# Mixed attention layer: stick-breaking and banded softmax units with split-precision projections

A Trainium2 kernel in raw Bass, and a series of changes to it. Each change is traced through the code, then its result is given.

The tensor engine projects 56 weight tiles into PSUM banks 0 to 2, each in four pieces that the scalar and vector engines split into high and low parts, counted by `hi_made`, `lo_made`, `piece_used`, `proj_done` and `proj_out`. Between the projections, six units run `stick_breaking` and ten run `band`, as software pipelines over the tensor, vector and scalar engines, with GpSimd keeping running sums for the first kind. Score banks rotate from step to step, as do the transpose banks of the width-two `band` units, and attention values gather in bank 7, which the vector engine gates and empties in `mix`, three times per pair. Counting semaphores order every reuse of a bank or buffer, and each engine's own program order fixes how far it can run ahead. An output projection and a normalisation follow once all 16 pairs are mixed.

## The inputs

The reference program's inputs, by name, type and shape:

~~~text
x_prompt: float32 [1, 1024, 2048]
x_sample: float32 [1, 32, 2048]
cache_a_k: float32 [1, 1, 512, 12, 64]
cache_a_v: float32 [1, 1, 512, 12, 64]
cache_b_k: float32 [1, 1, 128, 4, 64]
cache_b_v: float32 [1, 1, 128, 4, 64]
cache_c_k: float32 [1, 1, 512, 8, 64]
cache_c_v: float32 [1, 1, 512, 8, 64]
norm_pre: float32 [1, 2048]
norm_post: float32 [1, 2048]
w_in: float32 [1, 2048, 7168]
w_out: float32 [1, 2048, 2048]
attn_sinks: float32 [1, 12]
rel_bias: float32 [1, 8, 257]
~~~

## The kernel

This version passes the check below. Parts that the changes do not touch are left out, as marked.

~~~python
from contextlib import ExitStack
import concourse.bass as bass
import numpy as np
from concourse import mybir
F32, F32R, BF16 = mybir.dt.float32, mybir.dt.float32r, mybir.dt.bfloat16
ALU, ACT, AX = mybir.AluOpType, mybir.ActivationFunctionType, mybir.AxisListType
P = 128
D = 2048
KT = D // P
SEQ, DEC, PAST = 1024, 32, 512
TOK = SEQ + DEC
GROUPS = 3
GN = TOK // GROUPS
DH = 64
CHUNK = 64
H_A, H_B, H_BKV, H_C = 12, 12, 4, 8
W_A, W_B, KV_B, W_C = H_A * DH, H_B * DH, H_BKV * DH, H_C * DH
NA, NB, NC = H_A // 2, H_BKV // 2, H_C // 2
REP = H_B // H_BKV
WINDOW, CLIP = 128, 128
EPS = 1e-6
SCALE = DH ** -0.5
NEG = -1e30
E_CAP = 2.0 ** 60
A_Q, A_K, A_V, A_G = 0, W_A, 2 * W_A, 3 * W_A
B_Q = 4 * W_A
B_K, B_V, B_G = B_Q + W_B, B_Q + W_B + KV_B, B_Q + W_B + 2 * KV_B
C_Q = B_G + W_B
C_K, C_V, C_G = C_Q + W_C, C_Q + 2 * W_C, C_Q + 3 * W_C
PIECE = 512
RING = 4
TILES = 4 * NA + (2 + 2 * REP) * NB + 4 * NC
PAIRS = NA + REP * NB + NC
TT = SEQ // P
TR = 7
GATE_PARTS = 8
BQ = 4 * P
def a_steps():
    steps = []
    for j in range(SEQ // BQ):
        for h in range(2):
            for pos, i in enumerate(range(4 * j + 3, -1, -1)):
                steps.append((j, h, i, max(0, P * (i - 4 * j)), pos))
    return steps
A_STEPS = a_steps()
NSTEP_A = len(A_STEPS) + 2
LAST = [i == 0 for _, _, i, _, _ in A_STEPS]
R_BEFORE = [sum(not x for x in LAST[:t]) for t in range(len(LAST) + 1)]
BAND = [(m, h) for m in range(TT + 1) for h in range(2)]
NSTEP_B = len(BAND)
ENDS_A, ENDS_B = (7, 23, 25), (7, 15, 17)
def build(nc, x_prompt, x_sample, cache_a_k, cache_a_v, cache_b_k, cache_b_v, cache_c_k, cache_c_v,
# ... lines 53 to 55 left out
    with ctx:
        def sb(name, shape, dt=F32):
            return ctx.enter_context(nc.sbuf_tensor(name, shape, dt))
        def sem(name):
            return ctx.enter_context(nc.semaphore(name))
# ... lines 61 to 69 left out
        def cut(n):
            at[0] += n
            return arena[:, at[0] - n:at[0]]
# ... lines 73 to 76 left out
        vc = cut(4 * P).rearrange("p (b c) -> p b c", b=4)
        kcT = cut(4 * P)
        work0 = at[0]
        work = cut(4608)
        k_nat = work[:, 0:9 * P].rearrange("p (b c) -> p b c", b=9)
        e_buf = [work[:, 512 * i:512 * i + 512] for i in (0, 1)]
        sp_buf = [work[:, 512 * i:512 * i + 512] for i in (2, 3, 8)]
        r_buf = [work[:, 512 * i:512 * i + 512] for i in (4, 5)]
        wt_buf = [work[:, 512 * i:512 * i + 512] for i in (6, 7)]
        s_buf = [work[:, 640 * i:640 * i + 640] for i in (0, 1, 2)]
        pT_buf = [work[:, 640 * i:640 * i + 640] for i in (3, 4)]
        bias = work[:, 3200:4480].rearrange("p (h c) -> p h c", h=2)
        x_t = [arena[:, 1152 + D * i:1152 + D * i + D] for i in range(3)]
# ... lines 90 to 109 left out
        ext = arena[0:H_C, 10400 + 2 * P + 8:10400 + 2 * P + 8 + 384]
        ps = ctx.enter_context(nc.psum_tensor("ps", [P, 8 * 512], F32))
        def bank(b, n=512, r=P, c=0):
            return ps[0:r, 512 * b + c:512 * b + c + n]
        X = 3
        O_BANK = 7
        Z_BANKS = (3, 4, 5, 6, 0, 1)
        mixed_d = nc.dram_tensor("mixed_scratch", (D, TOK), F32, kind="Internal").ap()
        ext_d = nc.dram_tensor("rel_ext", (H_C, 384), F32, kind="Internal")
        toep_d = nc.dram_tensor("rel_toeplitz", (H_C, P, 2 * P), F32, kind="Internal").ap()
        x_in = [sem(f"x_in{i}") for i in range(3)]
        gain_in = sem("gain_in")
        x_sq, x_var, x_std, x_rstd, x_norm = (sem(n) for n in ("x_sq", "x_var", "x_std", "x_rstd", "x_norm"))
# ... lines 123 to 147 left out
        CONSTS = 9
        passed = {e.engine: sem(f"passed_{n}") for n, e in (("pe", nc.tensor), ("dve", nc.vector), ("pool", nc.gpsimd))}
        def a_tile(i, n):
            return 4 * i + n
        def b_tile(b, n):
            return 4 * NA + (2 + 2 * REP) * b + n
        def c_tile(c, n):
            return 4 * NA + (2 + 2 * REP) * NB + 4 * c + n
        def stored(kind, i, r=0):
            if kind == "a":
                return 16 * i + 1
            if kind == "b":
                return 16 * NA + 32 * (REP * i + r) + 1
            return 16 * NA + 32 * REP * NB + 16 * i + 1
        MIX_ALL = 16 * NA + 32 * REP * NB + 16 * NC + 1
        PARTS = (("a", NA), ("b", NB), ("c", NC))
        def numbers(kind, i):
            if kind == "a":
                return 4 * i, i, i
            if kind == "b":
                return b_tile(i, 0), NA + REP * i, NA + i
            return c_tile(i, 0), NA + REP * NB + i, NA + NB + i
        TOKSETS = ((0, 1, 2, 3), (4, 5, 6, 7, 8))
        NCH = D // PIECE
        END_PIECES, LAST_PIECES = 2, 4
        P3 = 4 * TILES
        def out_count(chunks):
            return sum(len(TOKSETS[c // NCH]) for c in range(chunks))
        def score_bank(nb, t):
            return (X + t % 4, 4) if nb == 2 else (X + 2 * (t % 2), 2)
        def turned(nb, t, n, r=P, c=0):
            return bank(t % 2 if nb == 2 else 0, n, r, c)
        block = ctx.enter_context(nc.Block())
        def wait_apart(eng, s, value):
            eng.wait_ge(s, value)
            eng.sem_inc(passed[eng.engine], 1)
        @block.sync
        def _(sp):
            def cols(T, base, halves=None):
                for q in range(4):
# ... lines 188 to 190 left out
                    if halves is None:
                        sp.dma_start(dst, w_in_v[:, 4 * q:4 * q + 4, bass.ds(base, P)]).then_inc(raw_in[q], 16)
                    else:
                        for s, b in enumerate(halves):
                            sp.dma_start(dst[:, :, 64 * s:64 * s + 64],
                                         w_in_v[:, 4 * q:4 * q + 4, bass.ds(b, 64)]).then_inc(raw_in[q], 8 * 2)
            def caches(kind, i):
# ... lines 198 to 202 left out
                for cache, dst, s in ((ck, kc, kc_in), (cv, vc, vc_in)):
                    src = cache[0, 0].rearrange("(b p) h d -> p b (h d)", p=P)
                    sp.dma_start(dst[:, 0:nb, :], src[:, :, bass.ds(P * i, P)]).then_inc(s, 16)
            def store(kind, i, which):
                kvn = numbers(kind, i)[2]
# ... lines 208 to 217 left out
            def store_mixed(pair, rows):
                sp.wait_ge(mix_made, 3 * pair + 4)
                n = P // len(rows)
                for s, row in enumerate(rows):
                    sp.dma_start(mixed_d[bass.ds(row, n), :], oT[n * s:n * s + n, :]).then_inc(mix_stored, 16)
# ... lines 223 to 251 left out
            for b in range(NB):
# ... lines 253 to 274 left out
                store_mixed(pair, [W_A + DH * h0, W_A + DH * (h0 + REP)])
            def unit_c(c, nxt):
                caches("c", c)
                cols(c_tile(c, 1), C_V + P * c)
                cols(c_tile(c, 2), C_Q + P * c)
                for s in (0, 1):
                    sp.dma_start(bias[:, s, 3 * P:5 * P], toep_d[bass.ds(2 * c + s, 1)].rearrange("o q k -> (o q) k")).then_inc(bias_in, 16)
                cols(c_tile(c, 3), C_G + P * c)
                store("c", c, 0)
                if nxt:
                    cols(c_tile(c + 1, 0), C_K + P * c + P)
                else:
                    for k in range(RING):
                        out_piece(0, 0, k)
                store("c", c, 1)
                if not nxt:
                    sp.wait_ge(proj_done, 3 * TILES)
                    sp.wait_ge(mix_stored, MIX_ALL - 16)
                    for j in range(4):
                        mixed_load(4 * j, min(4 * j + 4, KT - 1), mixed_in[j])
                store_mixed(NA + REP * NB + c, [W_A + W_B + P * c])
            def out_piece(g, n, k):
                pc = P3 + KT * NCH * g + KT * n + k
                sp.wait_ge(lo_made, pc - 3)
                sp.dma_start(w_raw[:, k % RING, :], w_out_v[:, k, bass.ds(PIECE * n, PIECE)]).then_inc(raw_in[k % RING], 16)
            def mixed_load(k0, k1, s):
                sp.dma_start(act_lo[:, k0:k1, :].bitcast(F32),
                             mixed_d[P * k0:P * k1, :].rearrange("(k p) t -> p k t", p=P)).then_inc(s, 16)
# ... lines 303 to 308 left out
            def gain_chunk(g, n):
                if not (g == 0 and n < 2):
                    sp.wait_ge(y_out, out_count(NCH * g + n - 1))
                sp.dma_start(post_gain[n % 2], norm_post[0, PIECE * n:PIECE * n + PIECE].partition_broadcast(P)).then_inc(post_in[n % 2], 16)
# ... lines 313 to 341 left out
        def _(pe):
            mm = nc.tensor.matmul
            def wait_for(s, value, apart):
                if apart:
                    wait_apart(pe, s, value)
                else:
                    pe.wait_ge(s, value)
# ... lines 349 to 359 left out
            def product(g, q):
# ... lines 361 to 367 left out
                return last
            def project(T):
                for q in range(4):
                    pe.wait_ge(lo_made, 4 * T + q + 1)
                    for g in range(GROUPS):
                        if q == 0:
                            pe.wait_ge(proj_out, 3 * T + g + 1)
                        last = product(g, q)
                        if q == 3:
                            last.then_inc(proj_done, 1)
                    if q < 3:
                        last.then_inc(piece_used, 1)
            def first_project(g):
                pe.wait_ge(x_lo, 4 * (3 * g + 3))
                pe.wait_ge(proj_out, g + 1)
                for q in range(4):
                    pe.wait_ge(lo_made, q + 1)
# ... lines 385 to 407 left out
            def turn_cache(kvn, nb):
                pe.wait_ge(kc_in, 16 * (kvn + 1))
                for n in range(nb):
                    last = nc.tensor.transpose(bank(X + 3, P, P, P * n), kc[:, n, :], ident[:, :])
                last.then_inc(tr_done, 1)
            def stick_breaking(i, T, pair, kvn):
                pe.wait_ge(proj_out, 3 * (T + 2) + 6)
                pe.wait_ge(tr_out, TR * kvn + TR)
                base = NSTEP_A * i
                def scores(t):
                    zb = Z_BANKS[t % 6]
                    if t == Z_BANKS.index(0):
                        pe.wait_ge(proj_out, 3 * (T + 3) + 6)
                    if t >= 6:
                        pe.wait_ge(w_ready, base + t - 5)
                    if t < len(A_STEPS):
                        j, h, kt, c0, _ = A_STEPS[t]
                        hp = slice(DH * h, DH * h + DH)
                        last = mm(bank(zb, BQ - c0, P, c0), kT[hp, P * kt:P * kt + P], qT[hp, BQ * j + c0:BQ * j + BQ],
                                  start=True, stop=False, skip_group_check=True)
                        if kt >= 4 * j:
                            last = mm(bank(zb, P, P, c0), ident_b[:, :], mask_b[:, :], start=False, stop=False,
                                      skip_group_check=True)
                    else:
                        h = t - len(A_STEPS)
                        hp = slice(DH * h, DH * h + DH)
                        for blk in range(5):
                            keys = kcT[hp, P * blk:P * blk + P] if blk < 4 else kT[hp, SEQ:SEQ + P]
                            mm(bank(zb, DEC, P, DEC * blk), keys, qT[hp, SEQ:TOK], start=(blk == 0), stop=False,
                               skip_group_check=True)
                        last = mm(bank(zb, DEC, P, DEC * 4), ident_b[:, :], mask_b[:, 0:DEC],
                                  start=False, stop=False, skip_group_check=True)
                    last.then_inc(z_ready, 1)
                def suffix(t):
                    zb = Z_BANKS[t % 6]
                    pe.wait_ge(sp_ready, base + t + 1)
                    sp_t = sp_buf[t % 3]
                    if t < len(A_STEPS):
                        j, h, kt, c0, pos = A_STEPS[t]
                        last = mm(bank(zb, BQ - c0, P, c0), neg_tri[:, :], sp_t[:, c0:BQ], start=False, stop=(pos == 0),
                                  skip_group_check=True)
                        if pos:
                            pe.wait_ge(r_ready, R_BEFORE[-1] * i + R_BEFORE[t])
                            c1 = A_STEPS[t - 1][3]
                            last = mm(bank(zb, BQ - c1, P, c1), neg_ones[:, :], r_buf[pos % 2][:, c1:BQ],
                                      start=False, stop=True, skip_group_check=True)
                    else:
                        mm(bank(zb, 5 * DEC), neg_tri[:, :], sp_t[:, 0:5 * DEC], start=False, stop=False,
                           skip_group_check=True)
                        for blk in range(1, 5):
                            later = sp_t[:, DEC * blk:DEC * blk + DEC].unsqueeze(1).broadcast_to([P, blk, DEC])
                            last = mm(bank(zb, DEC * blk), neg_ones[:, :], later, start=False, stop=(blk == 4),
                                      skip_group_check=True)
                    last.then_inc(t_done, 1)
                def values(t):
                    pe.wait_ge(w_ready, base + t + 1)
                    wt = wt_buf[t % 2]
                    if t in (0, 8, 24):
                        pe.wait_ge(mix_made, 3 * pair + (0, 8, 24).index(t) + 1)
                    if t < len(A_STEPS):
                        j, h, kt, c0, pos = A_STEPS[t]
                        hp = slice(DH * h, DH * h + DH)
                        last = mm(ps[hp, 512 * O_BANK + c0:512 * O_BANK + BQ], v_nat[:, kt, hp], wt[:, c0:BQ],
                                  start=(pos == 0), stop=(kt == 0), skip_group_check=True)
                    else:
                        h = t - len(A_STEPS)
                        hp = slice(DH * h, DH * h + DH)
                        for blk in range(5):
                            rows = P if blk < 4 else DEC
                            v = vc[:, blk, hp] if blk < 4 else v_nat[0:DEC, 8, hp]
                            last = mm(ps[hp, 512 * O_BANK:512 * O_BANK + DEC], v, wt[0:rows, DEC * blk:DEC * blk + DEC],
                                      start=(blk == 0), stop=(blk == 4), skip_group_check=True)
                    last.then_inc(o_done if t in ENDS_A else pv_done, 1)
                pe.wait_ge(vc_in, 16 * (kvn + 1))
                for t in range(NSTEP_A + 4):
                    if t < NSTEP_A:
                        scores(t)
                    if 0 <= t - 3 < NSTEP_A:
                        suffix(t - 3)
                    if 0 <= t - 4:
                        values(t - 4)
            def band(n, nb, T, pair, kvn):
                pe.wait_ge(proj_out, 3 * T + 6)
                pe.wait_ge(tr_out, TR * kvn + TR)
                pe.wait_ge(vc_in, 16 * (kvn + 1))
                pe.wait_ge(proj_out, 3 * T + 9)
                base = NSTEP_B * n
                nc_keys = P if nb == 2 else 4 * P
                def keys_of(m):
                    return P * min(m + 1, nb)
                def scores(t):
                    m, h = BAND[t]
                    hp = slice(DH * h, DH * h + DH)
                    sb_, before = score_bank(nb, t)
                    if t >= before:
                        wait_for(s_biased, base + t - before + 1, m == TT)
                    if m < TT:
                        nk = keys_of(m)
                        k0 = P * (m + 1) - nk
                        for c in range(0, nk, 512):
                            w = min(512, nk - c)
                            last = mm(bank(sb_, w, P, c), qT[hp, P * m:P * m + P], kT[hp, k0 + c:k0 + c + w],
                                      start=True, stop=True, skip_group_check=True)
                    else:
                        mm(bank(sb_, nc_keys, DEC), qT[hp, SEQ:TOK], kcT[hp, 0:nc_keys], start=True, stop=True,
                           skip_group_check=True)
                        last = mm(bank(sb_, DEC, DEC, nc_keys), qT[hp, SEQ:TOK], kT[hp, SEQ:TOK],
                                  start=(nc_keys == 512), stop=True, skip_group_check=True)
                    last.then_inc(s_ready, 1)
                def turn_p(t):
                    m, h = BAND[t]
                    before = 2 if nb == 2 else 1
                    if t >= before:
                        pe.wait_ge(pt_out, base + t - before + 1)
                    wait_for(p_normed, base + t + 1, m == TT)
                    s = s_buf[t % 3]
                    if m < TT:
                        for c in range(keys_of(m) // P):
                            last = nc.tensor.transpose(turned(nb, t, P, P, P * c), s[:, P * c:P * c + P], ident[:, :])
                    else:
                        for c in range(nc_keys // P):
                            nc.tensor.transpose(turned(nb, t, DEC, P, DEC * c), s[0:DEC, P * c:P * c + P], ident[0:DEC, 0:DEC])
                        c = nc_keys // P
                        last = nc.tensor.transpose(turned(nb, t, DEC, DEC, DEC * c), s[0:DEC, nc_keys:nc_keys + DEC],
                                                   ident[0:DEC, 0:DEC])
                    last.then_inc(pt_done, 1)
                def values(t):
                    m, h = BAND[t]
                    hp = slice(DH * h, DH * h + DH)
                    pe.wait_ge(pt_out, base + t + 1)
                    if t in (0, 8, 16):
                        pe.wait_ge(mix_made, 3 * pair + t // 8 + 1)
                    pT = pT_buf[t % 2]
                    if m < TT:
                        nk = keys_of(m) // P
                        out = ps[hp, 512 * O_BANK + P * (m % 4):512 * O_BANK + P * (m % 4) + P]
                        for c in range(nk):
                            last = mm(out, v_nat[:, m + 1 - nk + c, hp], pT[:, P * c:P * c + P],
                                      start=(c == 0), stop=(c == nk - 1), skip_group_check=True)
                    else:
                        out = ps[hp, 512 * O_BANK:512 * O_BANK + DEC]
                        for c in range(nc_keys // P):
                            mm(out, vc[:, c, hp], pT[:, DEC * c:DEC * c + DEC], start=(c == 0), stop=False,
                               skip_group_check=True)
                        c = nc_keys // P
                        last = mm(out, v_nat[0:DEC, 8, hp], pT[0:DEC, DEC * c:DEC * c + DEC], start=False, stop=True,
                                  skip_group_check=True)
                    last.then_inc(o_done if t in ENDS_B else bpv_done, 1)
                pe.wait_ge(proj_out, 3 * T + 9)
                for t in range(NSTEP_B + 4):
                    if t < NSTEP_B:
                        scores(t)
                    if 0 <= t - 2 < NSTEP_B:
                        turn_p(t - 2)
                    if 0 <= t - 4:
                        values(t - 4)
            def key_values(kind, T, kvn):
                project(T + 1)
                pe.wait_ge(proj_out, 3 * T + 6)
                turn_rows(kT, kvn, 0)
                turn_cache(kvn, 1 if kind == "b" else 4)
                project(T + 2)
                pe.wait_ge(proj_out, 3 * (T + 1) + 6)
                turn_rows(oT, kvn, 4)
                project(T + 3)
            with pe.Fori(0, NA) as i:
                T, pair, kvn = numbers("a", i)
                key_values("a", T, kvn)
                stick_breaking(i, T, pair, kvn)
                project(T + 4)
            with pe.Fori(0, NB) as b:
                T, pair, kvn = numbers("b", b)
                key_values("b", T, kvn)
                for r in range(REP):
                    if r:
                        project(T + 2 + 2 * r)
                        project(T + 3 + 2 * r)
                    band(REP * b + r, 2, T + 2 + 2 * r, pair + r, kvn)
                project(T + 2 + 2 * REP)
            def unit_c(c):
                T, pair, kvn = numbers("c", c)
                key_values("c", T, kvn)
                band(REP * NB + c, 5, T + 2, pair, kvn)
            with pe.Fori(0, NC - 1) as c:
                unit_c(c)
                project(4 * NA + (2 + 2 * REP) * NB + 4 * c + 4)
            unit_c(NC - 1)
            pe.wait_ge(mix_made, 3 * PAIRS + 1)
            def out_chunk(g, n, first, last_chunk=False):
                toks = TOKSETS[g]
                ends = LAST_PIECES if last_chunk else END_PIECES
                by_piece = [(k, j) for k in range(KT - ends) for j in range(len(toks))]
                by_tile = [(k, j) for j in range(len(toks)) for k in range(KT - ends, KT)]
                for k, j in by_piece + by_tile:
                    if j == 0:
                        if first:
                            pe.wait_ge(mx_lo, k + 1)
                        pe.wait_ge(lo_made, P3 + KT * (NCH * g + n) + k + 1)
                    if k == 0 and not first:
                        before = (0, NCH * len(TOKSETS[0]))[g] + len(toks) * n + j - len(toks) + 1
                        if g == 1 and isinstance(n, int) and n == 0:
                            before = min(j + 1, len(TOKSETS[0])) + (NCH - 1) * len(TOKSETS[0])
                        pe.wait_ge(y_out, before)
                    th = act_hi_t[:, TOK * k + P * toks[j]:TOK * k + P * toks[j] + P]
                    tl = act_lo_t[:, TOK * k + P * toks[j]:TOK * k + P * toks[j] + P]
                    mm(bank(j), th, w_hi[:, k % RING, :], start=(k == 0), stop=False)
                    mm(bank(j), th, w_lo[:, k % RING, :], start=False, stop=False)
                    last = mm(bank(j), tl, w_hi[:, k % RING, :], start=False, stop=(k == KT - 1))
                    if k == KT - 1:
                        last.then_inc(y_done, 1)
                    elif j == len(toks) - 1:
                        last.then_inc(piece_used, 1)
# ... lines 620 to 627 left out
        def _(act):
            fn = nc.scalar.activation
            def x_std_of(t):
                rows = P if t < TT else DEC
                act.wait_ge(x_in[t % 3], 16 * (t // 3 + 1))
                fn(squares_x[0:rows, :], x_t[t % 3][0:rows, :], ACT.Square, accum_out=ssq[0:rows, t:t + 1]).then_inc(x_sq, 1)
                act.wait_ge(x_var, t + 1)
                fn(std_x[0:rows, t % 3:t % 3 + 1], var[0:rows, t:t + 1], ACT.Sqrt).then_inc(x_std, 1)
            def x_high(t):
                rows = P if t < TT else DEC
                for g in range(4):
                    act.wait_ge(xt_done, 4 * t + g + 1)
                    fn(act_hi[:, 4 * g:4 * g + 4, P * t:P * t + rows],
                       bank(X + g, 4 * rows).rearrange("p (k t) -> p k t", k=4), ACT.Copy).then_inc(x_hi, 1)
            x_std_of(0)
            for t in range(TT + 1):
# ... lines 644 to 646 left out
                if t == 1:
                    for q in range(4):
                        act.wait_ge(raw_in[q], 16)
                        fn(w_hi[:, q, :], w_raw[:, q, :], ACT.Copy).then_inc(hi_made, 1)
            def split(T, raw):
                for q in range(4):
                    act.wait_ge(raw_in[q], raw)
                    if q < 3:
                        act.wait_ge(piece_used, 3 * T + q + 1)
                    else:
                        act.wait_ge(proj_done, 3 * T + 3)
                    fn(w_hi[:, q, :], w_raw[:, q, :], ACT.Copy).then_inc(hi_made, 1)
            def rows_out(dst, kvn, lot):
                for g in range(3):
                    act.wait_ge(tr_done, TR * kvn + lot + g + 1)
                    if g < 2:
                        fn(dst[:, 4 * g:4 * g + 4, :], bank(X + g).rearrange("p (b c) -> p b c", b=4),
                           ACT.Copy).then_inc(tr_out, 1)
                    else:
                        fn(dst[0:DEC, 8, :], bank(X + g, P, DEC), ACT.Copy).then_inc(tr_out, 1)
            def keys_out(kind, kvn):
                act.wait_ge(k_stored, 32 * kvn + 1)
                rows_out(k_nat, kvn, 0)
                nb = 1 if kind == "b" else 4
                act.wait_ge(tr_done, TR * kvn + 4)
                fn(kcT[:, 0:P * nb], bank(X + 3, P * nb), ACT.Copy).then_inc(tr_out, 1)
            def values_out(kvn):
                act.wait_ge(v_stored, 32 * kvn + 1)
                rows_out(v_nat, kvn, 4)
            def gate(T, pair, kvn, st):
                act.wait_ge(proj_out, 3 * T + 6)
                act.wait_ge(tr_done, TR * kvn + TR)
                act.wait_ge(mix_stored, st)
                fn(oT[:, :], gT[:, :], ACT.Exp, scale=-1.0).then_inc(gate_exp, 1)
            def values_done(s, ends, steps, n, pair, t):
                if t in ends:
                    act.wait_ge(o_done, 3 * pair + ends.index(t) + 1)
                else:
                    act.wait_ge(s, (steps - 3) * n + sum(x not in ends for x in range(t + 1)))
            def stick_breaking(i, pair, kvn):
                act.wait_ge(k_stored, 32 * kvn + 33)
                base = NSTEP_A * i
                def span(t):
                    return (A_STEPS[t][3], BQ) if t < len(A_STEPS) else (0, 5 * DEC)
                for t in range(NSTEP_A + 3):
                    if t < NSTEP_A:
                        a, b = span(t)
                        act.wait_ge(z_ready, base + t + 1)
                        if t >= 2:
                            act.wait_ge(sp_ready, base + t - 1)
                        fn(e_buf[t % 2][:, a:b], bank(Z_BANKS[t % 6], b - a, P, a), ACT.Exp).then_inc(e_ready, 1)
                    u = t - 1
                    if 0 <= u < NSTEP_A:
                        a, b = span(u)
                        act.wait_ge(e_capped, base + u + 1)
                        fn(e_buf[u % 2][:, a:b], e_buf[u % 2][:, a:b], ACT.Ln, bias=1.0).then_inc(l_ready, 1)
                    u = t - 3
                    if u >= 0:
                        a, b = span(u)
                        act.wait_ge(t_done, base + u + 1)
                        if u >= 2:
                            values_done(pv_done, ENDS_A, NSTEP_A, i, pair, u - 2)
                        fn(wt_buf[u % 2][:, a:b], bank(Z_BANKS[u % 6], b - a, P, a), ACT.Exp).then_inc(w_ready, 1)
            def band(n, nb, pair):
                base = NSTEP_B * n
                ncb = 1 if nb == 2 else 4
                for t in range(NSTEP_B + 2):
                    if t < NSTEP_B:
                        m, h = BAND[t]
                        rows = P if m < TT else DEC
                        nk = P * min(m + 1, nb) if m < TT else P * ncb + DEC
                        act.wait_ge(s_biased, base + t + 1)
                        s = s_buf[t % 3][0:rows, 0:nk + (nb == 2)]
                        fn(s, s, ACT.Exp, bias=neg_max[0:rows, t:t + 1], scale=-1.0,
                           accum_out=row_sum[0:rows, t:t + 1]).then_inc(p_exp, 1)
                    u = t - 2
                    if u >= 0:
                        m, h = BAND[u]
                        act.wait_ge(pt_done, base + u + 1)
                        if u >= 2:
                            values_done(bpv_done, ENDS_B, NSTEP_B, n, pair, u - 2)
                        if m < TT:
                            nk = P * min(m + 1, nb)
                            fn(pT_buf[u % 2][:, 0:nk], turned(nb, u, nk), ACT.Copy).then_inc(pt_out, 1)
                        else:
                            c = DEC * ncb
                            fn(pT_buf[u % 2][:, 0:c], turned(nb, u, c), ACT.Copy)
                            fn(pT_buf[u % 2][0:DEC, c:c + DEC], turned(nb, u, DEC, DEC, c), ACT.Copy).then_inc(pt_out, 1)
            act.preload_act_table_set("natural_log_exp_and_others")
            with act.Fori(0, NA) as i:
                T, pair, kvn = numbers("a", i)
                split(T, 16 * T + 32)
                split(T + 1, 16 * T + 48)
                keys_out("a", kvn)
# ... lines 741 to 745 left out
            RB = 16 * 4 * NA
            UB = 16 * 2 + 32 * 2 * REP
# ... lines 748 to 764 left out
            RC = RB + UB * NB
# ... lines 766 to 778 left out
            def mixed_hi(k):
                act.wait_ge(mixed_in[k // 4], 16 if k < KT - 1 else 32)
                fn(act_hi[:, k, :], act_lo[:, k, :].bitcast(F32), ACT.Copy).then_inc(mx_hi, 1)
            for k in range(4):
                mixed_hi(k)
            def std_of(tt):
                rows = P if tt < TT else DEC
                act.wait_ge(yv_var, tt + 1)
                fn(std_y[0:rows, tt:tt + 1], var_y[0:rows, tt:tt + 1], ACT.Sqrt).then_inc(yv_std, 1)
            def squares(g, n, j):
                rows = P if TOKSETS[g][j] < TT else DEC
                act.wait_ge(y_done, out_count(NCH * g + n) + j + 1)
                fn(y[0:rows, j, PIECE * n:PIECE * n + PIECE], bank(j, 512, rows), ACT.Square,
                   accum_out=ssq_y[0:rows, 4 * TOKSETS[g][j] + n:4 * TOKSETS[g][j] + n + 1]).then_inc(y_sq, 1)
            def next_hi(g, n, k):
# ... lines 794 to 796 left out
                else:
                    act.wait_ge(y_done, out_count(NCH * g + n + 1))
                fn(w_hi[:, k % RING, :], w_raw[:, k % RING, :], ACT.Copy).then_inc(hi_made, 1)
            for g in (0, 1):
                for n in range(NCH):
# ... lines 802 to 810 left out
                    if g == 1 and n == 0:
                        act.wait_ge(y_stored, 16 * len(TOKSETS[0]))
                    if last_chunk:
                        for j in range(tiles):
# ... lines 815 to 825 left out
        def _(dve):
            v = nc.vector
            for g in range(GROUPS):
                v.memset(small[:, 150 + g:151 + g], 0.0).then_inc(proj_out, 1)
            v.memset(small[:, 155:156], 0.0).then_inc(mix_made, 1)
            v.memset(kT[:, TOK:TOK + P - DEC], 0.0)
# ... lines 832 to 864 left out
            def low(pc, q):
                dve.wait_ge(hi_made, pc + 1)
                v.tensor_tensor(w_lo[:, q, :], w_raw[:, q, :], w_hi[:, q, :].bitcast(F32), ALU.subtract).then_inc(lo_made, 1)
            x_scale(0)
            for t in range(TT + 1):
# ... lines 870 to 872 left out
                if t == 1:
                    for q in range(4):
                        low(q, q)
            def tile(T, dst, scale=None):
                for q in range(4):
                    if q == 3:
                        for g in range(GROUPS):
                            dve.wait_ge(proj_done, 3 * T + g + 1)
                            d = dst[:, GN * g:GN * g + GN]
                            if scale is None:
                                v.tensor_copy(d, bank(g, GN)).then_inc(proj_out, 1)
                            else:
                                v.tensor_scalar(d, bank(g, GN), scale, None, ALU.mult).then_inc(proj_out, 1)
                    low(4 * T + 4 + q, q)
            def make_gate(pair, c):
# ... lines 888 to 895 left out
            def mix(pair, n):
                a, b = (0, BQ, SEQ)[n], (BQ, SEQ, TOK)[n]
                dve.wait_ge(o_done, 3 * pair + n + 1)
                dve.wait_ge(gate_made, 3 * GATE_PARTS * pair + 3 * -(-b * GATE_PARTS // TOK))
                v.tensor_tensor(oT[:, a:b], bank(O_BANK, b - a), gT[:, a:b], ALU.mult).then_inc(mix_made, 1)
            def stick_breaking(i, pair):
                base = NSTEP_A * i
                def span(t):
                    return (A_STEPS[t][3], BQ) if t < len(A_STEPS) else (0, 5 * DEC)
                for t in range(NSTEP_A + 1):
                    if t == 12:
                        mix(pair, 0)
                    if t < NSTEP_A:
                        a, b = span(t)
                        dve.wait_ge(e_ready, base + t + 1)
                        v.tensor_scalar(e_buf[t % 2][:, a:b], e_buf[t % 2][:, a:b], E_CAP, None, ALU.min).then_inc(e_capped, 1)
                    if 0 <= t - 2 < GATE_PARTS:
                        make_gate(pair, t - 2)
                    u = t - 1
                    if u >= 0:
                        a, b = span(u)
                        dve.wait_ge(l_ready, base + u + 1)
                        if u >= 3:
                            dve.wait_ge(t_done, base + u - 2)
                            dve.wait_ge(r_ready, R_BEFORE[-1] * i + R_BEFORE[min(u - 2, len(A_STEPS))])
                        v.tensor_tensor(sp_buf[u % 3][:, a:b], bank(Z_BANKS[u % 6], b - a, P, a), e_buf[u % 2][:, a:b],
                                        ALU.max).then_inc(sp_ready, 1)
                mix(pair, 1)
                mix(pair, 2)
            def band(n, nb, pair):
                base = NSTEP_B * n
                ncb = 1 if nb == 2 else 4
                for t in range(NSTEP_B + 1):
                    if t == 12:
                        mix(pair, 0)
                    if t < NSTEP_B:
                        m, h = BAND[t]
                        rows = P if m < TT else DEC
                        nk = P * min(m + 1, nb) if m < TT else P * ncb + DEC
                        a = P * nb - nk if m < TT else 0
                        if t == 0:
                            dve.wait_ge(bias_made, n + 1)
                        if t >= 3:
                            dve.wait_ge(pt_done, base + t - 2)
                        wait_apart(dve, s_ready, base + t + 1)
                        if nb == 2:
                            v.tensor_copy(s_buf[t % 3][0:rows, nk:nk + 1], neg_sink[0:rows, h:h + 1])
                        v.tensor_tensor_reduce(out=s_buf[t % 3][0:rows, 0:nk], in0=bank(score_bank(nb, t)[0], nk, rows),
                                               in1=bias[0:rows, h, a:a + nk], scale=-1.0,
                                               scalar=neg_sink[0:rows, h:h + 1] if nb == 2 else -NEG,
                                               op0=ALU.add, op1=ALU.min, accum_out=neg_max[0:rows, t:t + 1]).then_inc(s_biased, 1)
                    if 0 <= t - 2 < GATE_PARTS:
                        make_gate(pair, t - 2)
                    u = t - 1
                    if u >= 0:
                        m, h = BAND[u]
                        rows = P if m < TT else DEC
                        nk = P * min(m + 1, nb) if m < TT else P * ncb + DEC
                        dve.wait_ge(p_exp, base + u + 1)
                        r = rden[0:rows, u:u + 1]
                        v.reciprocal(r, row_sum[0:rows, u:u + 1]).then_inc(den_made, 1)
                        dve.wait_ge(den_made, base + u + 1)
                        s = s_buf[u % 3][0:rows, 0:nk]
                        v.tensor_scalar(s, s, r, None, ALU.mult).then_inc(p_normed, 1)
                mix(pair, 1)
                mix(pair, 2)
# ... lines 962 to 982 left out
            with dve.Fori(0, NC) as c:
# ... lines 984 to 988 left out
                tile(T + 3, gT)
                dve.wait_ge(bias_in, 64 * REP * NB + 32 * c + 32)
                for h in (0, 1):
                    v.tensor_scalar(bias[:, h, 0:3 * P], mask_c[:, 0:3 * P], bias[:, h, 3 * P:3 * P + 1], None, ALU.add)
# ... lines 993 to 996 left out
            def mixed_lo(k):
                dve.wait_ge(mx_hi, k + 1)
                v.tensor_tensor(act_lo[:, k, :], act_lo[:, k, :].bitcast(F32), act_hi[:, k, :].bitcast(F32),
                                ALU.subtract).then_inc(mx_lo, 1)
            for k in range(4):
                mixed_lo(k)
            def rows_of(tt):
                return P if tt < TT else DEC
# ... lines 1005 to 1010 left out
            def variance(tt):
                vy = var_y[0:rows_of(tt), tt:tt + 1]
                v.tensor_reduce(vy, ssq_y[0:rows_of(tt), 4 * tt:4 * tt + 4], AX.X, ALU.add).then_inc(yv_sum, 1)
                dve.wait_ge(yv_sum, tt + 1)
                v.tensor_scalar(vy, vy, 1.0 / D, EPS, ALU.mult, ALU.add).then_inc(yv_var, 1)
# ... lines 1016 to 1057 left out
        def _(pool):
            gp = nc.gpsimd
            gp.dma_start(tab, rel_bias[0]).then_inc(rel_in, 16)
            gp.memset(ident[:, :], 0.0).then_inc(consts, 1)
            gp.memset(ident_b[:, :], 0.0).then_inc(consts, 1)
            gp.memset(neg_tri[:, :], -1.0).then_inc(consts, 1)
# ... lines 1064 to 1085 left out
            def suffix_sums(i):
                base = NSTEP_A * i
                for t, (j, h, kt, c0, pos) in enumerate(A_STEPS):
                    if LAST[t]:
                        continue
                    if t:
                        pool.wait_ge(t_done, base + t)
                    if pos:
                        pool.wait_ge(r_ready, R_BEFORE[-1] * i + R_BEFORE[t])
                    wait_apart(pool, sp_ready, base + t + 1)
                    dst, s = r_buf[(pos + 1) % 2], sp_buf[t % 3]
                    if pos == 0:
                        gp.tensor_copy(dst[:, c0:BQ], s[:, c0:BQ]).then_inc(r_ready, 1)
                        continue
                    c1 = A_STEPS[t - 1][3]
                    if c0 < c1:
                        gp.tensor_copy(dst[:, c0:c1], s[:, c0:c1])
                    gp.tensor_tensor(dst[:, c1:BQ], r_buf[pos % 2][:, c1:BQ], s[:, c1:BQ], ALU.add).then_inc(r_ready, 1)
            with pool.Fori(0, NA) as i:
                suffix_sums(i)
# ... lines 1106 to 1112 left out
            pool.wait_ge(y_stored, 16 * (TT + 1))
            pool.wait_ge(k_stored, 32 * (NA + NB + NC) + 1)
            pool.wait_ge(v_stored, 32 * (NA + NB + NC) + 1)
            pool.wait_ge(cache_moved, 64)
def alibi_table():
    def geometric(m):
        start = 2.0 ** (-8.0 / m)
        return [start ** (i + 1) for i in range(m)]
# ... lines 1121 to 1127 left out
_INS = ['x_prompt', 'x_sample', 'cache_a_k', 'cache_a_v', 'cache_b_k', 'cache_b_v', 'cache_c_k', 'cache_c_v',
        'norm_pre', 'norm_post', 'w_in', 'w_out', 'attn_sinks', 'rel_bias']
_OUTS = [(1, SEQ, D), (1, DEC, D), (1, 1, SEQ, H_A, DH), (1, 1, SEQ, H_A, DH), (1, 1, DEC, H_A, DH), (1, 1, DEC, H_A, DH),
         (1, 1, WINDOW, H_BKV, DH), (1, 1, WINDOW, H_BKV, DH), (1, 1, WINDOW, H_BKV, DH), (1, 1, WINDOW, H_BKV, DH),
         (1, 1, PAST, H_C, DH), (1, 1, PAST, H_C, DH), (1, 1, PAST, H_C, DH), (1, 1, PAST, H_C, DH)]
def kernel(**inputs):
# ... lines 1134 to 1137 left out
    for name in _INS + ['alibi']:
        a = alibi_table() if name == 'alibi' else np.ascontiguousarray(inputs[name])
        arrays[f"in_{name}_dram"] = a
        args.append(nc.dram_tensor(f"in_{name}_dram", a.shape, mybir.dt.from_np(a.dtype), kind="ExternalInput").ap())
    for i, shape in enumerate(_OUTS):
        args.append(nc.dram_tensor(f"out_{i}_dram", shape, F32, kind="ExternalOutput").ap())
# ... lines 1144 to 1147 left out
~~~

## The check

Each version is built for the chip and then run in the instruction-level simulator with its race detector on. The run must end, and the outputs must be finite and agree with the reference within bounds. A version can fail by a data race (a PSUM bank conflict among them), a semaphore race, a deadlock, NaN or inf, wrong values, a read of memory that it has not written, or a refusal by the build. The simulator fills memory that was never written with NaN and refuses most reads of bytes that still belong to an earlier tile.

## Change 1, to the kernel above

~~~diff
--- before.py
+++ after.py
@@ -175,8 +175,8 @@
             return sum(len(TOKSETS[c // NCH]) for c in range(chunks))
         def score_bank(nb, t):
             return (X + t % 4, 4) if nb == 2 else (X + 2 * (t % 2), 2)
-        def turned(nb, t, n, r=P, c=0):
-            return bank(t % 2 if nb == 2 else 0, n, r, c)
+        def turned(t, n, r=P, c=0):
+            return ps[0:r, 768 * (t % 2) + c:768 * (t % 2) + c + n]
         block = ctx.enter_context(nc.Block())
         def wait_apart(eng, s, value):
             eng.wait_ge(s, value)
@@ -523,12 +523,12 @@
                     s = s_buf[t % 3]
                     if m < TT:
                         for c in range(keys_of(m) // P):
-                            last = nc.tensor.transpose(turned(nb, t, P, P, P * c), s[:, P * c:P * c + P], ident[:, :])
+                            last = nc.tensor.transpose(turned(t, P, P, P * c), s[:, P * c:P * c + P], ident[:, :])
                     else:
                         for c in range(nc_keys // P):
-                            nc.tensor.transpose(turned(nb, t, DEC, P, DEC * c), s[0:DEC, P * c:P * c + P], ident[0:DEC, 0:DEC])
+                            nc.tensor.transpose(turned(t, DEC, P, DEC * c), s[0:DEC, P * c:P * c + P], ident[0:DEC, 0:DEC])
                         c = nc_keys // P
-                        last = nc.tensor.transpose(turned(nb, t, DEC, DEC, DEC * c), s[0:DEC, nc_keys:nc_keys + DEC],
+                        last = nc.tensor.transpose(turned(t, DEC, DEC, DEC * c), s[0:DEC, nc_keys:nc_keys + DEC],
                                                    ident[0:DEC, 0:DEC])
                     last.then_inc(pt_done, 1)
                 def values(t):
@@ -727,11 +727,11 @@
                             values_done(bpv_done, ENDS_B, NSTEP_B, n, pair, u - 2)
                         if m < TT:
                             nk = P * min(m + 1, nb)
-                            fn(pT_buf[u % 2][:, 0:nk], turned(nb, u, nk), ACT.Copy).then_inc(pt_out, 1)
+                            fn(pT_buf[u % 2][:, 0:nk], turned(u, nk), ACT.Copy).then_inc(pt_out, 1)
                         else:
                             c = DEC * ncb
-                            fn(pT_buf[u % 2][:, 0:c], turned(nb, u, c), ACT.Copy)
-                            fn(pT_buf[u % 2][0:DEC, c:c + DEC], turned(nb, u, DEC, DEC, c), ACT.Copy).then_inc(pt_out, 1)
+                            fn(pT_buf[u % 2][:, 0:c], turned(u, c), ACT.Copy)
+                            fn(pT_buf[u % 2][0:DEC, c:c + DEC], turned(u, DEC, DEC, c), ACT.Copy).then_inc(pt_out, 1)
             act.preload_act_table_set("natural_log_exp_and_others")
             with act.Fori(0, NA) as i:
                 T, pair, kvn = numbers("a", i)
~~~

The change gives the transposed probabilities of `band` two alternating PSUM regions 768 columns apart for both widths, leaving the `pt_out` wait in `turn_p` as it was. Two things are to be checked: whether bank 2 holds no live projection output when odd-step transposes write it, and whether `pt_out` keeps `turn_p` out of bank 1 while the scalar engine still copies the previous step from it.

`unit_c` calls `band` with `T + 2` after `key_values` has issued the projections of tiles T + 1 to T + 3 into banks 0 to 2. The wait `pe.wait_ge(proj_out, 3 * T + 9)` then asks for 3 * (T + 3) + 6: three increments from the memsets and three for each tile through T + 3, each attached to the vector instruction that reads `bank(g, GN)`. Bank 2 is read out before the first step.

At width five an even step covers columns 0 to 639 and an odd one 768 to 1407, so both touch bank 1, columns 512 to 1023. There `before` is 1, and the wait for base + t counts the copies of steps 0 to t - 1, all finished.

At width two `before` is 2, so the copy of step t - 1 may still run. Even steps end at column 255 in bank 0 and odd steps lie in 768 to 1023 of bank 1, so that copy reads the other bank. `values(17)` waits for all 18 copies before the next projection.

Verdict: it passes the check.

Result: the version passed the check.

## Change 2, to the kernel above

~~~diff
--- before.py
+++ after.py
@@ -173,10 +173,6 @@
         P3 = 4 * TILES
         def out_count(chunks):
             return sum(len(TOKSETS[c // NCH]) for c in range(chunks))
-        def score_bank(nb, t):
-            return (X + t % 4, 4) if nb == 2 else (X + 2 * (t % 2), 2)
-        def turned(nb, t, n, r=P, c=0):
-            return bank(t % 2 if nb == 2 else 0, n, r, c)
         block = ctx.enter_context(nc.Block())
         def wait_apart(eng, s, value):
             eng.wait_ge(s, value)
@@ -498,9 +494,9 @@
                 def scores(t):
                     m, h = BAND[t]
                     hp = slice(DH * h, DH * h + DH)
-                    sb_, before = score_bank(nb, t)
-                    if t >= before:
-                        wait_for(s_biased, base + t - before + 1, m == TT)
+                    sb_ = X + 2 * (t % 2)
+                    if t >= 2:
+                        wait_for(s_biased, base + t - 1, m == TT)
                     if m < TT:
                         nk = keys_of(m)
                         k0 = P * (m + 1) - nk
@@ -516,19 +512,18 @@
                     last.then_inc(s_ready, 1)
                 def turn_p(t):
                     m, h = BAND[t]
-                    before = 2 if nb == 2 else 1
-                    if t >= before:
-                        pe.wait_ge(pt_out, base + t - before + 1)
+                    if t >= 1:
+                        pe.wait_ge(pt_out, base + t)
                     wait_for(p_normed, base + t + 1, m == TT)
                     s = s_buf[t % 3]
                     if m < TT:
                         for c in range(keys_of(m) // P):
-                            last = nc.tensor.transpose(turned(nb, t, P, P, P * c), s[:, P * c:P * c + P], ident[:, :])
+                            last = nc.tensor.transpose(bank(0, P, P, P * c), s[:, P * c:P * c + P], ident[:, :])
                     else:
                         for c in range(nc_keys // P):
-                            nc.tensor.transpose(turned(nb, t, DEC, P, DEC * c), s[0:DEC, P * c:P * c + P], ident[0:DEC, 0:DEC])
+                            nc.tensor.transpose(bank(0, DEC, P, DEC * c), s[0:DEC, P * c:P * c + P], ident[0:DEC, 0:DEC])
                         c = nc_keys // P
-                        last = nc.tensor.transpose(turned(nb, t, DEC, DEC, DEC * c), s[0:DEC, nc_keys:nc_keys + DEC],
+                        last = nc.tensor.transpose(bank(0, DEC, DEC, DEC * c), s[0:DEC, nc_keys:nc_keys + DEC],
                                                    ident[0:DEC, 0:DEC])
                     last.then_inc(pt_done, 1)
                 def values(t):
@@ -554,13 +549,13 @@
                                   skip_group_check=True)
                     last.then_inc(o_done if t in ENDS_B else bpv_done, 1)
                 pe.wait_ge(proj_out, 3 * T + 9)
-                for t in range(NSTEP_B + 4):
+                for t in range(NSTEP_B + 3):
                     if t < NSTEP_B:
                         scores(t)
                     if 0 <= t - 2 < NSTEP_B:
                         turn_p(t - 2)
-                    if 0 <= t - 4:
-                        values(t - 4)
+                    if 0 <= t - 3:
+                        values(t - 3)
             def key_values(kind, T, kvn):
                 project(T + 1)
                 pe.wait_ge(proj_out, 3 * T + 6)
@@ -727,11 +722,11 @@
                             values_done(bpv_done, ENDS_B, NSTEP_B, n, pair, u - 2)
                         if m < TT:
                             nk = P * min(m + 1, nb)
-                            fn(pT_buf[u % 2][:, 0:nk], turned(nb, u, nk), ACT.Copy).then_inc(pt_out, 1)
+                            fn(pT_buf[u % 2][:, 0:nk], bank(0, nk), ACT.Copy).then_inc(pt_out, 1)
                         else:
                             c = DEC * ncb
-                            fn(pT_buf[u % 2][:, 0:c], turned(nb, u, c), ACT.Copy)
-                            fn(pT_buf[u % 2][0:DEC, c:c + DEC], turned(nb, u, DEC, DEC, c), ACT.Copy).then_inc(pt_out, 1)
+                            fn(pT_buf[u % 2][:, 0:c], bank(0, c), ACT.Copy)
+                            fn(pT_buf[u % 2][0:DEC, c:c + DEC], bank(0, DEC, DEC, c), ACT.Copy).then_inc(pt_out, 1)
             act.preload_act_table_set("natural_log_exp_and_others")
             with act.Fori(0, NA) as i:
                 T, pair, kvn = numbers("a", i)
@@ -926,7 +921,7 @@
                 base = NSTEP_B * n
                 ncb = 1 if nb == 2 else 4
                 for t in range(NSTEP_B + 1):
-                    if t == 12:
+                    if t == 11:
                         mix(pair, 0)
                     if t < NSTEP_B:
                         m, h = BAND[t]
@@ -940,7 +935,7 @@
                         wait_apart(dve, s_ready, base + t + 1)
                         if nb == 2:
                             v.tensor_copy(s_buf[t % 3][0:rows, nk:nk + 1], neg_sink[0:rows, h:h + 1])
-                        v.tensor_tensor_reduce(out=s_buf[t % 3][0:rows, 0:nk], in0=bank(score_bank(nb, t)[0], nk, rows),
+                        v.tensor_tensor_reduce(out=s_buf[t % 3][0:rows, 0:nk], in0=bank(X + 2 * (t % 2), nk, rows),
                                                in1=bias[0:rows, h, a:a + nk], scale=-1.0,
                                                scalar=neg_sink[0:rows, h:h + 1] if nb == 2 else -NEG,
                                                op0=ALU.add, op1=ALU.min, accum_out=neg_max[0:rows, t:t + 1]).then_inc(s_biased, 1)
~~~

The change makes both widths of `band` use two alternating score regions and one transpose region that starts in bank 0, and moves `values` and `mix(pair, 0)` one step earlier. Two things are to be checked: whether `values(7)` can signal `o_done` before the vector engine must pass `mix(pair, 0)` at step 11, and whether the `s_biased` and `pt_out` waits cover every reuse of the score and transpose banks.

`values(7)` is issued in pass 10, behind `scores(10)` and `turn_p(8)`. These need `s_biased` of step 8, `p_normed` of step 8 and `pt_out` of step 7. The vector engine normalises step 8 in its step 9, and the scalar engine copies step 7 in its own step 9, after the exponential of step 9. No vector work past step 9 is needed, and the eight `make_gate` calls fall in steps 2 to 9. So `o_done` arrives for `mix(pair, 0)` at step 11, and `values(8)` in pass 11 then gets its `mix_made`.

Scores alternate between banks 3 and 4 and banks 5 and 6. Step t overwrites step t - 2, and `s_biased` of base + t - 1 counts steps 0 to t - 2, each signalled by the `tensor_tensor_reduce` that reads the bank.

The transpose region starts at column 0 of bank 0 in every step, and at width five it runs on into bank 1. `pt_out` of base + t counts the copies of every earlier step. In one pass `turn_p(t - 2)` and `values(t - 3)` wait for the same count, base + t - 2, so in passes 3 to 19 the earlier `values` adds no new `pt_out` wait.

Verdict: it passes the check.

Result: the version passed the check.

## Change 3, on top of change 2

~~~diff
--- before.py
+++ after.py
@@ -80,7 +80,7 @@
         work = cut(4608)
         k_nat = work[:, 0:9 * P].rearrange("p (b c) -> p b c", b=9)
         e_buf = [work[:, 512 * i:512 * i + 512] for i in (0, 1)]
-        sp_buf = [work[:, 512 * i:512 * i + 512] for i in (2, 3, 8)]
+        sp_buf = [work[:, 512 * i:512 * i + 512] for i in (2, 3)]
         r_buf = [work[:, 512 * i:512 * i + 512] for i in (4, 5)]
         wt_buf = [work[:, 512 * i:512 * i + 512] for i in (6, 7)]
         s_buf = [work[:, 640 * i:640 * i + 640] for i in (0, 1, 2)]
@@ -113,7 +113,6 @@
             return ps[0:r, 512 * b + c:512 * b + c + n]
         X = 3
         O_BANK = 7
-        Z_BANKS = (3, 4, 5, 6, 0, 1)
         mixed_d = nc.dram_tensor("mixed_scratch", (D, TOK), F32, kind="Internal").ap()
         ext_d = nc.dram_tensor("rel_ext", (H_C, 384), F32, kind="Internal")
         toep_d = nc.dram_tensor("rel_toeplitz", (H_C, P, 2 * P), F32, kind="Internal").ap()
@@ -411,11 +410,9 @@
                 pe.wait_ge(tr_out, TR * kvn + TR)
                 base = NSTEP_A * i
                 def scores(t):
-                    zb = Z_BANKS[t % 6]
-                    if t == Z_BANKS.index(0):
-                        pe.wait_ge(proj_out, 3 * (T + 3) + 6)
-                    if t >= 6:
-                        pe.wait_ge(w_ready, base + t - 5)
+                    zb = X + t % 4
+                    if t >= 4:
+                        pe.wait_ge(w_ready, base + t - 3)
                     if t < len(A_STEPS):
                         j, h, kt, c0, _ = A_STEPS[t]
                         hp = slice(DH * h, DH * h + DH)
@@ -435,9 +432,9 @@
                                   start=False, stop=False, skip_group_check=True)
                     last.then_inc(z_ready, 1)
                 def suffix(t):
-                    zb = Z_BANKS[t % 6]
+                    zb = X + t % 4
                     pe.wait_ge(sp_ready, base + t + 1)
-                    sp_t = sp_buf[t % 3]
+                    sp_t = sp_buf[t % 2]
                     if t < len(A_STEPS):
                         j, h, kt, c0, pos = A_STEPS[t]
                         last = mm(bank(zb, BQ - c0, P, c0), neg_tri[:, :], sp_t[:, c0:BQ], start=False, stop=(pos == 0),
@@ -683,25 +680,25 @@
                 base = NSTEP_A * i
                 def span(t):
                     return (A_STEPS[t][3], BQ) if t < len(A_STEPS) else (0, 5 * DEC)
-                for t in range(NSTEP_A + 3):
+                for t in range(NSTEP_A + 2):
                     if t < NSTEP_A:
                         a, b = span(t)
                         act.wait_ge(z_ready, base + t + 1)
                         if t >= 2:
                             act.wait_ge(sp_ready, base + t - 1)
-                        fn(e_buf[t % 2][:, a:b], bank(Z_BANKS[t % 6], b - a, P, a), ACT.Exp).then_inc(e_ready, 1)
+                        fn(e_buf[t % 2][:, a:b], bank(X + t % 4, b - a, P, a), ACT.Exp).then_inc(e_ready, 1)
                     u = t - 1
                     if 0 <= u < NSTEP_A:
                         a, b = span(u)
                         act.wait_ge(e_capped, base + u + 1)
                         fn(e_buf[u % 2][:, a:b], e_buf[u % 2][:, a:b], ACT.Ln, bias=1.0).then_inc(l_ready, 1)
-                    u = t - 3
+                    u = t - 2
                     if u >= 0:
                         a, b = span(u)
                         act.wait_ge(t_done, base + u + 1)
                         if u >= 2:
                             values_done(pv_done, ENDS_A, NSTEP_A, i, pair, u - 2)
-                        fn(wt_buf[u % 2][:, a:b], bank(Z_BANKS[u % 6], b - a, P, a), ACT.Exp).then_inc(w_ready, 1)
+                        fn(wt_buf[u % 2][:, a:b], bank(X + u % 4, b - a, P, a), ACT.Exp).then_inc(w_ready, 1)
             def band(n, nb, pair):
                 base = NSTEP_B * n
                 ncb = 1 if nb == 2 else 4
@@ -898,7 +895,7 @@
                 def span(t):
                     return (A_STEPS[t][3], BQ) if t < len(A_STEPS) else (0, 5 * DEC)
                 for t in range(NSTEP_A + 1):
-                    if t == 12:
+                    if t == 11:
                         mix(pair, 0)
                     if t < NSTEP_A:
                         a, b = span(t)
@@ -910,10 +907,10 @@
                     if u >= 0:
                         a, b = span(u)
                         dve.wait_ge(l_ready, base + u + 1)
-                        if u >= 3:
-                            dve.wait_ge(t_done, base + u - 2)
-                            dve.wait_ge(r_ready, R_BEFORE[-1] * i + R_BEFORE[min(u - 2, len(A_STEPS))])
-                        v.tensor_tensor(sp_buf[u % 3][:, a:b], bank(Z_BANKS[u % 6], b - a, P, a), e_buf[u % 2][:, a:b],
+                        if u >= 2:
+                            dve.wait_ge(t_done, base + u - 1)
+                            dve.wait_ge(r_ready, R_BEFORE[-1] * i + R_BEFORE[min(u - 1, len(A_STEPS))])
+                        v.tensor_tensor(sp_buf[u % 2][:, a:b], bank(X + u % 4, b - a, P, a), e_buf[u % 2][:, a:b],
                                         ALU.max).then_inc(sp_ready, 1)
                 mix(pair, 1)
                 mix(pair, 2)
@@ -1088,7 +1085,7 @@
                     if pos:
                         pool.wait_ge(r_ready, R_BEFORE[-1] * i + R_BEFORE[t])
                     wait_apart(pool, sp_ready, base + t + 1)
-                    dst, s = r_buf[(pos + 1) % 2], sp_buf[t % 3]
+                    dst, s = r_buf[(pos + 1) % 2], sp_buf[t % 2]
                     if pos == 0:
                         gp.tensor_copy(dst[:, c0:BQ], s[:, c0:BQ]).then_inc(r_ready, 1)
                         continue
~~~

The change cuts `stick_breaking` to four score banks and two `sp_buf` buffers, and moves the `wt_buf` exponential and `mix(pair, 0)` one step earlier. Two things are to be checked: whether the `t_done` and `r_ready` waits let every reader of `sp_buf[u % 2]` finish before its overwrite, and whether the `w_ready` and `o_done` waits close no cycle with `suffix` and `values` at lags three and four.

The readers of `sp_buf[u % 2]` from step u - 2 are `suffix(u - 2)` and, where `LAST` is false, the GpSimd sum of that step. `dve.wait_ge(t_done, base + u - 1)` counts suffixes 0 to u - 2. `R_BEFORE[min(u - 1, len(A_STEPS))]` counts the GpSimd sums of steps 0 to u - 2. Both readers have finished before the overwrite.

In pass t, `scores(t)` and `values(t - 4)` both wait for `w_ready` of base + t - 3, the weights of step t - 4. The scalar engine makes them in its step t - 2, after `suffix(t - 4)` of pass t - 1 and `values(t - 6)` of pass t - 2. `suffix(t - 3)` needs vector step t - 2, which needs scores through t - 2 and suffixes through t - 5. Every wait points to an earlier pass.

`values(7)`, in pass 11, follows `suffix(8)`, which needs vector step 9, so `mix(pair, 0)` at step 11 gets `o_done`. `values(8)` comes in pass 12. Scores stay in banks 3 to 6, clear of projection banks.

Verdict: it passes the check.

Result: the version passed the check.

## Change 4, on top of change 2

~~~diff
--- before.py
+++ after.py
@@ -475,13 +475,14 @@
                                       start=(blk == 0), stop=(blk == 4), skip_group_check=True)
                     last.then_inc(o_done if t in ENDS_A else pv_done, 1)
                 pe.wait_ge(vc_in, 16 * (kvn + 1))
-                for t in range(NSTEP_A + 4):
+                pe.wait_ge(proj_out, 3 * (T + 3) + 6)
+                for t in range(NSTEP_A + 3):
                     if t < NSTEP_A:
                         scores(t)
-                    if 0 <= t - 3 < NSTEP_A:
-                        suffix(t - 3)
-                    if 0 <= t - 4:
-                        values(t - 4)
+                    if 0 <= t - 2 < NSTEP_A:
+                        suffix(t - 2)
+                    if 0 <= t - 3:
+                        values(t - 3)
             def band(n, nb, T, pair, kvn):
                 pe.wait_ge(proj_out, 3 * T + 6)
                 pe.wait_ge(tr_out, TR * kvn + TR)
~~~

The change runs `suffix` and `values` one step earlier in the tensor engine's `stick_breaking` loop, and adds a `proj_out` wait ahead of it. Two things are to be checked: whether `proj_out` can reach `3 * (T + 3) + 6` without any score of this unit, and whether the vector engine can reach `mix(pair, 0)` at step 12 while `values(8)` holds the tensor engine on `mix_made`.

`key_values` issues `project(T + 3)` before `stick_breaking`. The vector engine's `tile` reads that result out behind `proj_done` and `hi_made`, and `split` waits for `raw_in`, `piece_used` and `proj_done`. In the version it starts from, `scores(4)` already waits for `3 * (T + 3) + 6`, while the printed vector and scalar step loops both need step 4's scores and contain no `tile` or `split`. The readout therefore stands before both loops, and no score is needed to reach the count.

`values(8)` is now in pass 11. When it holds the tensor engine, scores 0 to 11, suffixes 0 to 9 and values 0 to 7 have been issued. Vector step 11 needs `e_ready` of step 11, `l_ready` of step 10 and `t_done` of base + 8. The scalar engine supplies the first two in its step 11, from `scores(11)`, `sp_ready` through step 9 and `e_capped` of step 10.

The vector engine thus reaches step 12, where `o_done` from `values(7)` lets `mix(pair, 0)` signal. The weights of step 8 come last in scalar step 11 and also need `suffix(8)` and `values(6)`, both issued.

Verdict: it passes the check.

Result: the version passed the check.

## Change 5, on top of change 3

~~~diff
--- before.py
+++ after.py
@@ -472,13 +472,14 @@
                                       start=(blk == 0), stop=(blk == 4), skip_group_check=True)
                     last.then_inc(o_done if t in ENDS_A else pv_done, 1)
                 pe.wait_ge(vc_in, 16 * (kvn + 1))
-                for t in range(NSTEP_A + 4):
+                pe.wait_ge(proj_out, 3 * (T + 3) + 6)
+                for t in range(NSTEP_A + 3):
                     if t < NSTEP_A:
                         scores(t)
-                    if 0 <= t - 3 < NSTEP_A:
-                        suffix(t - 3)
-                    if 0 <= t - 4:
-                        values(t - 4)
+                    if 0 <= t - 2 < NSTEP_A:
+                        suffix(t - 2)
+                    if 0 <= t - 3:
+                        values(t - 3)
             def band(n, nb, T, pair, kvn):
                 pe.wait_ge(proj_out, 3 * T + 6)
                 pe.wait_ge(tr_out, TR * kvn + TR)
@@ -566,7 +567,6 @@
                 T, pair, kvn = numbers("a", i)
                 key_values("a", T, kvn)
                 stick_breaking(i, T, pair, kvn)
-                project(T + 4)
             with pe.Fori(0, NB) as b:
                 T, pair, kvn = numbers("b", b)
                 key_values("b", T, kvn)
~~~

The change runs `suffix` and `values` one step earlier in `stick_breaking`, adds a `proj_out` wait before its loop, and removes `project(T + 4)` from the tensor engine's first unit loop. Two things are to be checked: whether `w_ready` and `sp_ready` close no cycle at the shorter lags, and whether every tile awaited through `proj_done`, `piece_used` and `proj_out` is still projected.

In pass t, `scores(t)` waits for the weights of step t - 4, which scalar step t - 2 makes after `suffix(t - 4)` of pass t - 2 and `values(t - 6)` of pass t - 3. `suffix(t - 2)` needs vector step t - 1, which needs scores through t - 1 and suffixes through t - 4. `values(t - 3)` needs scalar step t - 1 and `suffix(t - 3)` of pass t - 1. Each wait points to an earlier pass, so the lags close no circle.

With i = 0, `project(T + 4)` was the projection of tile 4. The next unit has T = 4, and `key_values` opens with `project(5)`, which waits for `lo_made` of 21. That increment is `low(20, 0)`, which waits for `hi_made` of 21.

`hi_made` stands at 20: four for tile 0 and four from each split of tiles 0 to 3. The next is the first piece of `split(T, 16 * T + 32)`, waiting for `piece_used` of 13. Tiles 0 to 3 give 12, and a thirteenth lies inside `project(5)`, behind its own wait. Tensor, vector and scalar engines stand in a circle.

Verdict: it deadlocks.

Result: the version deadlocked.

~~~text
DeadlockException: Deadlock detected!
simulate(): machine quiescent with 7 timeline(s) still parked — deadlock:
  Core 0: PE waits for DVE, DVE waits for ACT, ACT waits for PE.
  The program has branches, so an instruction said to be still to come may never run.
  Core 0: PE is stuck at I-13050 (FusedRegOps, just before kernel.py:360): lo_made (Sem122) is 20 and must be >= 21. DVE I-10017 (TensorTensor, kernel.py:859) adds 1 on each pass of its loop, and DVE is stuck in that loop at I-10017; 187 more instructions would add to it.
  Core 0: DVE is stuck at I-10017 (TensorTensor, kernel.py:859): hi_made (Sem121) is 20 and must be >= 21. ACT I-7758 (Activation, kernel.py:650) adds 1 on each pass of its loop, and ACT is stuck in that loop at I-7758; 187 more instructions would add to it.
[cut]
~~~
